# A change to a kernel

A Trainium2 kernel in Tile for eight cores. Each change is traced through the code before it is run; then its result is given, and at the end why.

## The inputs

From the reference program:

~~~python
D_MODEL = 1024
BATCH = 1
SEQ = 256
DEPTH = 2
DN_HEADS = 8
DN_DK = 128
DN_DV = 128
DN_CONV = 4
DN_CHUNK = 64
SB_HEADS = 8
SB_DH = 64
SB_BLOCK = 128
D_FF = 3584
N_EXPERTS = 8
TOP_K = 2
MOE_BLOCK = 128
EPS = 1e-6
N_DENSE = (DEPTH + 1) // 2
N_MOE = DEPTH // 2
N_BRANCH = 2
DN_QK = DN_HEADS * DN_DK
DN_V = DN_HEADS * DN_DV
SB_W = SB_HEADS * SB_DH
_WIDTHS = (2 * DN_QK + DN_V, DN_V, DN_HEADS, DN_HEADS, SB_W, SB_W, SB_W, N_BRANCH * D_MODEL)
IN_COLS = sum(_WIDTHS)
SPLIT_AT = tuple(int(s) for s in np.cumsum(_WIDTHS)[:-1])
kernel_name = "hybrid_deltanet_stickbreaking_moe_adaln"
_drawn_inputs = setup_float32
def setup_float32(seed: int = 0) -> dict:
    key = jax.random.key(0)
    ks = jax.random.split(key, 26)
    f32 = jnp.float32
    def nrm(k, shape, scale):
        return jax.random.normal(k, shape, f32) * scale
    L = DEPTH
    dt = jnp.exp(jax.random.uniform(ks[9], (L, DN_HEADS), f32, math.log(1e-3), math.log(1e-1)))
    return {
        "x": nrm(ks[0], (BATCH, SEQ, D_MODEL), 1.0),
        "c": nrm(ks[1], (BATCH, D_MODEL), 1.0),
        "ada_w": nrm(ks[2], (L, D_MODEL, 6 * D_MODEL), 0.5 * D_MODEL ** -0.5),
        "ada_b": nrm(ks[3], (L, 6 * D_MODEL), 0.02),
        "norm_mix": 1.0 + nrm(ks[4], (L, D_MODEL), 0.05),
        "norm_ffn": 1.0 + nrm(ks[5], (L, D_MODEL), 0.05),
        "w_in": nrm(ks[6], (L, D_MODEL, IN_COLS), D_MODEL ** -0.5),
        "conv_w": nrm(ks[7], (L, DN_CONV, 2 * DN_QK + DN_V), DN_CONV ** -0.5),
        "dn_a_log": jnp.log(jax.random.uniform(ks[8], (L, DN_HEADS), f32, 1.0, 16.0)),
        "dn_dt_bias": dt + jnp.log(-jnp.expm1(-dt)),
        "dn_out_norm": 1.0 + nrm(ks[10], (L, DN_DV), 0.05),
        "w_up_dn": nrm(ks[11], (L, DN_V, D_MODEL), DN_V ** -0.5),
        "w_up_sb": nrm(ks[12], (L, SB_W, D_MODEL), SB_W ** -0.5),
        "w_out": nrm(ks[13], (L, D_MODEL, D_MODEL), D_MODEL ** -0.5),
        "ffn_w1": nrm(ks[14], (N_DENSE, D_MODEL, D_FF), D_MODEL ** -0.5),
        "ffn_w3": nrm(ks[15], (N_DENSE, D_MODEL, D_FF), D_MODEL ** -0.5),
        "ffn_w2": nrm(ks[16], (N_DENSE, D_FF, D_MODEL), D_FF ** -0.5),
        "router_w": nrm(ks[17], (N_MOE, D_MODEL, N_EXPERTS), D_MODEL ** -0.5),
        "router_b": nrm(ks[18], (N_MOE, N_EXPERTS), 0.01),
        "moe_w1": nrm(ks[19], (N_MOE, N_EXPERTS, D_MODEL, D_FF), D_MODEL ** -0.5),
        "moe_w3": nrm(ks[20], (N_MOE, N_EXPERTS, D_MODEL, D_FF), D_MODEL ** -0.5),
        "moe_w2": nrm(ks[21], (N_MOE, N_EXPERTS, D_FF, D_MODEL), D_FF ** -0.5),
        "final_norm": 1.0 + nrm(ks[22], (D_MODEL,), 0.05),
    }
def setup_float32(seed=0):
    import zlib
    import numpy as np
    out = dict(_drawn_inputs(seed))
    spreads = {}
    factors = {'norm_mix': 2.989, 'dn_out_norm': 5.083, 'router_b': 32.734, 'norm_ffn': 4.529}
    for name, (base, spread) in spreads.items():
        noise = np.random.default_rng([zlib.crc32(name.encode()), seed]).standard_normal(out[name].shape)
        drawn = base * np.exp(spread * noise) if base else spread * noise
        out[name] = __import__('jax').numpy.asarray(drawn.astype(out[name].dtype))
    for name, factor in factors.items():
        out[name] = (out[name] * factor).astype(out[name].dtype)
    return out
def setup_inputs():
    return {k: jnp.asarray(v).astype(jnp.bfloat16) for k, v in setup_float32(0).items()}
~~~

## The kernel

This version passes the check below. Parts that the changes do not touch are left out, as marked.

~~~python
import numpy as np
import concourse.bass as bass
from concourse import mybir
ALL = ("core_a", "core_b", "hbm")
F32 = mybir.dt.float32
F16 = mybir.dt.float16
BF = mybir.dt.bfloat16
ALU = mybir.AluOpType
AF = mybir.ActivationFunctionType
AX = mybir.AxisListType
GROUPS = [list(range(8))]
EPS = 1e-6
LN_SET = "natural_log_exp_and_others"
SILU_SET = "silu_and_others"
NW = 962
C_K, C_Q, C_V, C_SV, C_BA, C_SQ, C_Z, C_GD, C_GS = 0, 128, 256, 384, 448, 450, 578, 706, 834
def input_shard_spec():
    return {
        "c": (None, ALL),
        "ada_w": (None, ALL, None),
        "norm_ffn": (None, ALL),
        "final_norm": (ALL,),
# ... lines 23 to 53 left out
N_TAB = 15
def kernel(tc, ins, outs):
    nc = tc.nc
    table = nc.inline_tensor(_tables())
    DEP = lambda cls: mybir.DependencyInfo(cls, mybir.DependencyReason.DATA)
    NOSYNC, SYNC = mybir.DependencyClass.NoSync, mybir.DependencyClass.Sync
# ... lines 60 to 62 left out
    psp = tc.psum_pool(name="psp", bufs=1)
    with sb as sb, sbw as sbw, bigp as big, psp as psp, tc.manual_schedule(engines={mybir.EngineType.SP}):
        rot = {"banks": list(range(8)), "i": 0}
        def bank(b, dt=F32):
            return psp.tile([128, 512 if dt == F32 else 1024], dt, name=f"ps{b}", tag=f"ps{b}")
        def ps(dt=F32):
            rot["i"] += 1
            return bank(rot["banks"][rot["i"] % len(rot["banks"])], dt)
        def S(shape, dt, name, tag=None):
            return sb.tile(shape, dt, name=name, tag=tag or name)
        CH = 8192
        A0, A1 = 14 * CH, 20 * CH
        reg = {"next": A0, "off": {}, "on": True}
        SZ = {F32: 4, F16: 2, BF: 2}
        def WO(shape, dt, name, tag=None, bufs=1):
            return sbw.tile(shape, dt, name=name, tag=tag or name, bufs=bufs)
        def RX(shape, name):
            t = sbw.tile([128, 8 * 258], F16, name=name, tag="rx", bufs=3)
            return t[0:shape[0], 0:8 * shape[2]].rearrange("p (r f) -> p r f", r=8)
        def W(shape, dt, name, bufs=1):
            if not reg["on"]:
                return WO(shape, dt, name)
            if name == "X" and name not in reg["off"]:
                reg["off"]["X"] = reg["next"]
                reg["next"] += 3072
            if name not in reg["off"]:
                size = (int(np.prod(shape[1:])) * SZ[dt] + 31) // 32 * 32
                reg["off"][name] = reg["next"]
                reg["next"] += size * bufs
                assert reg["next"] <= A1, (name, reg["next"] - A1)
            return big.tile(shape, dt, name=name, tag="A_" + name, offset=reg["off"][name], bufs=bufs)
        phase = {"pre": None, "insts": []}
        def act_phase(set_name):
            pre = nc.scalar.preload_act_table_set(set_name)
            for i in phase["insts"]:
                tc.add_manual_dep(pre.ins, i.ins.name, DEP(NOSYNC), reason="table order")
            phase["pre"], phase["insts"] = pre, []
        def act(out, in_, func, **kw):
            i = nc.scalar.activation(out, in_, func, **kw)
            if phase["pre"] is not None:
                tc.add_manual_dep(i.ins, phase["pre"].ins.name, DEP(NOSYNC), reason="table order")
            phase["insts"].append(i)
            return i
        act_phase(LN_SET)
        def bt(shape, dt, name, off):
            return big.tile(shape, dt, name=name, offset=off)
        w_in = [big.tile([128, 8, NW], BF, name=f"w_in{l}", tag="w_in", offset=12 * CH, bufs=1) for l in range(1)]
# ... lines 110 to 113 left out
        def ld(out, in_, gate=None):
            i = nc.sync.dma_start(out=out, in_=in_)
            if gate is not None:
                tc.add_manual_dep(i.ins, gate.ins.name, DEP(SYNC), reason="paced load")
            return i
# ... lines 119 to 124 left out
        xf = big.tile([128, 2, 1024], BF, name="xf", offset=A0)
# ... lines 126 to 128 left out
        V_AB, V_CW, V_NM, V_NF, V_FN, V_ON = 0, 12, 36, 38, 40, 41
        NV = 43
# ... lines 131 to 144 left out
        def w_in_dmas(l, gate=None):
            src = ins["w_in"][l].rearrange("(k p) c -> p k c", p=128)
            if l:
                w_in.append(big.tile([128, 8, NW], BF, name=f"w_in{l}", tag="w_in", offset=12 * CH, bufs=1))
# ... lines 149 to 154 left out
            def one(e):
                def go(gate=None):
                    if e is None:
                        ld(wb[:], src[:, :, 4096:4112], gate)
                        nc.gpsimd.tensor_copy(t[:, :, C_BA:C_BA + 2], wb[:].rearrange("p k (a h) -> p k a h", a=2)[:, :, :, bass.ds(pid, 1)].rearrange("p k a h -> p k (a h)"))
                    else:
                        ld(t[:, :, e[0]:e[0] + e[1]], src[:, :, bass.ds(e[2], e[1])], gate)
                return go
# ... lines 163 to 165 left out
            def a(gate=None):
                t = S([128, 8, 128], BF, f"wud{l}", "wud")
                ld(t[:], ins["w_up_dn"][l].rearrange("(k p) c -> p k c", p=128), gate)
                wud.append(t)
            def b(gate=None):
                t = S([64, 8, 128], BF, f"wus{l}", "wus")
                ld(t[:], ins["w_up_sb"][l].rearrange("(k p) c -> p k c", p=64), gate)
                wus.append(t)
            def c(gate=None):
                t = S([128, 8, 128], BF, f"wo{l}", "wo")
                ld(t[:], ins["w_out"][l].rearrange("(k p) c -> p k c", p=128), gate)
                wo.append(t)
            return [b, a, c]
        m1, m3, m2 = [], [], []
        def moe_dmas():
            r = []
            for i in range(7):
                for j, (lst, nm) in enumerate(((m1, "moe_w1"), (m3, "moe_w3"))):
                    for h in range(2):
                        def go(gate=None, i=i, j=j, lst=lst, nm=nm, h=h):
                            if h == 0:
                                lst.append(bt([128, 8, 512], BF, f"{nm}_{i}", (2 * i + j) * CH))
                            ld(lst[i][:, 4 * h:4 * h + 4, :], ins[nm][0, 0].rearrange("(k p) c -> p k c", p=128)[:, 4 * h:4 * h + 4, i * 512:(i + 1) * 512], gate)
                        r.append(go)
            return r
        def w2_dmas():
            r = []
            for i in range(7):
                for h in range(2):
                    def go(gate=None, i=i, h=h):
                        if h == 0:
                            m2.append(bt([128, 4, 1024], BF, f"moe_w2_{i}", (14 + i if i < 6 else 0) * CH))
                        ld(m2[i][:, 2 * h:2 * h + 2, :], ins["moe_w2"][0, 0].rearrange("(k p) c -> p k c", p=128)[:, i * 4 + 2 * h:i * 4 + 2 * h + 2, :], gate)
                    r.append(go)
            return r
        bulk = []
        def pump(n, gate=None):
            for _ in range(min(n, len(bulk))):
                bulk.pop(0)(gate)
# ... lines 205 to 207 left out
        T = lambda n: tab[:, n, :]
# ... lines 209 to 239 left out
        def build_diag(l):
            for i in range(12):
                (nc.gpsimd if l else nc.vector).tensor_scalar(diag[l][:, i, :], idbf[:], vec[:, V_CW + 12 * l + i:V_CW + 12 * l + i + 1], None, op0=ALU.mult)
# ... lines 243 to 257 left out
        def bcast(out, in_, pattern, kind="repeat"):
            with tc.collective(replica_groups=GROUPS, shared_outs=[out], sems=1) as cc:
                inc = cc.remote_dma_broadcast_einops(out, in_, remote_sem=cc.sems[0], **{kind: pattern})
                cc.wait_inc(cc.sems[0], inc, acquire=[out])
# ... lines 262 to 279 left out
        def make_wsc(l, which):
            nrm = V_NM + l if which == 0 else V_NF + l
            s = 1 if which == 0 else 4
            nc.vector.scalar_tensor_tensor(wsc[:, 2 * l + which:2 * l + which + 1], mods[l][:, s:s + 1], 1.0, vec[:, nrm:nrm + 1], op0=ALU.add, op1=ALU.mult)
# ... lines 284 to 291 left out
                nc.tensor.matmul(pad[:, o:o + 2], ada[0][:, j * 1024 + r * 128:j * 1024 + r * 128 + 128], cact[:], start=True, stop=True)
        snda = S([128, 16], F32, "snda")
        g_snda = nc.vector.reduce_sum(snda[:], pad[:, 0:32].rearrange("p (n e) -> p n e", e=2), axis=AX.X)
        rcva = S([128, 8, 16], F32, "rcva")
        bcast(rcva[:], snda[:], "R p f -> S p R f")
        ssq = S([128, 2], F32, "ssq")
        for t in range(2):
            junk = W([128, 1024], BF, "X")
            g_sq = act(junk[:], xf[:, t, :], AF.Square, accum_out=ssq[:, t:t + 1])
        ld(tab[:, 2:N_TAB, :], tsrc[:, 2:N_TAB, :], g_sq)
        for g in w0[3:5]:
            g(g_sq)
        nc.gpsimd.tensor_copy(trils[:], T(T_TRILS))
        ld(xb[:], ins["x"][0].rearrange("(t p) d -> p t d", p=128)[:, :, bass.ds(pid * 128, 128)], g_sq)
        for g in w0[5:]:
            g(g_sq)
        ld(ada[0][:, 2048:6144], ins["ada_w"][0, :, 2048:6144], g_sq)
        ld(ada[1][:], ins["ada_w"][1], g_sq)
        ld(rbb[:], ins["router_b"][:, :].broadcast_to([128, 8]))
        ld(rw[:], ins["router_w"][0])
        for g in up_dmas(0):
            g()
        ld(f1[:], ins["ffn_w1"][0].rearrange("(k p) c -> p k c", p=128))
        ld(f3[:], ins["ffn_w3"][0].rearrange("(k p) c -> p k c", p=128))
        ld(f2[:], ins["ffn_w2"][0].rearrange("(k p) c -> p k c", p=112))
        bulk += moe_dmas()
        pump(2)
        reda = S([128, 16], F32, "reda")
        nc.vector.reduce_sum(reda[:], rcva[:].rearrange("p r n -> p n r"), axis=AX.X)
        nc.vector.tensor_tensor(reda[:], reda[:], veca[:, 0:16], ALU.add)
        wsa = S([128, 8], F32, "wsa")
        nc.vector.scalar_tensor_tensor(wsa[:], reda[:, 8:16], 1.0, veca[:, 16:24], op0=ALU.add, op1=ALU.mult)
        ha0 = sbw.tile([128, 8 * 258], F16, name="ha0", tag="rx", bufs=3)[:].rearrange("p (r f) -> p r f", r=8)
        nc.vector.tensor_copy(ha0[:, :, 256:257].rearrange("p r o -> p (r o)"), reda[:, 0:8])
        for k in range(8):
            xk_ = pxT[k // 4][:, (k % 4) * 256:(k % 4) * 256 + 256]
            if k % 2:
                nc.vector.tensor_scalar(ha0[:, k, 0:256], xk_, wsa[:, k:k + 1], None, op0=ALU.mult)
            else:
                act(ha0[:, k, 0:256], xk_, AF.Copy, scale=wsa[:, k:k + 1])
        gates_ = {}
        def stats_part(n_extra=0, extra=None):
            sq = WO([128, 256], BF, "dg")
            act(sq[:], xs[:], AF.Square)
            p = ps()
            for t in range(2):
                nc.tensor.matmul(p[:, t:t + 1], sq[:, 128 * t:128 * t + 128], onesbf[:, 0:1], start=True, stop=True)
            if extra:
                extra(p)
            st = WO([128, 2 + n_extra], F32, f"sts{n_extra}")
            gates_["st"] = nc.vector.tensor_copy(st[:], p[:, 0:2 + n_extra])
            sa = WO([128, 8, 2 + n_extra], F32, f"sta{n_extra}")
            return st, sa
        def bcast2(out, in_, sa, st):
            with tc.collective(replica_groups=GROUPS, shared_outs=[out, sa], sems=2) as cc:
                i0 = cc.remote_dma_broadcast_einops(out, in_, remote_sem=cc.sems[0], repeat="R p f -> S p R f")
                i1 = cc.remote_dma_broadcast_einops(sa, st, remote_sem=cc.sems[1], repeat="R p f -> S p R f")
                cc.wait_inc(cc.sems[0], i0, acquire=[out])
                cc.wait_inc(cc.sems[1], i1, acquire=[sa])
        def stats_sum(sa, n):
            red = WO([128, n], F32, f"str{n}")
            gates_["red"] = nc.vector.reduce_sum(red[:], sa[:].rearrange("p r n -> p n r"), axis=AX.X)
            return red
        def send_h(l, which):
            pay = WO([128, 258], F16, "pay")
            i = 2 * l + which
            nc.vector.tensor_scalar(pay[:, 0:256], xs[:], wsc[:, i:i + 1], None, op0=ALU.mult)
            s = 0 if which == 0 else 3
            nc.vector.tensor_copy(pay[:, 256:258], mods[l][:, s:s + 1].to_broadcast([128, 2]))
            st, sa = stats_part()
            ha = RX([128, 8, 258], "ha")
            warm(14, pay[:, 0:256])
            bcast2(ha[:], pay[:], sa[:], st[:])
            paced(l, which)
            return ha, stats_sum(sa, 2)
        def mk_rb(red):
            p = ps()
            with tc.high_priority():
                for t in range(2):
                    nc.tensor.matmul(p[:, 128 * t:128 * t + 128], red[:, t:t + 1].to_broadcast([128, 128]), id32[:], start=True, stop=True)
            rb = WO([128, 256], F32, "rb")
            act(rb[:], p[:, 0:256], AF.Ln, scale=1.0 / 1024, bias=epsc[:, 0:1])
            act(rb[:], rb[:], AF.Exp, scale=-0.5)
            return rb
        def warm(n, src, alloc=None):
            p = (alloc or ps)()
            for _ in range(n):
                nc.tensor.matmul(p[:, 0:256], id16, src, start=True, stop=True)
        def paced(l, which):
            g = gates_["st"]
            if (l, which) == (0, 1):
                bulk[0:0] = w_in_dmas(1)
                pump(10, g)
                pump(1, g)
            elif (l, which) == (1, 0):
                for f in up_dmas(1):
                    f(g)
                pump(15, g)
        def weave(main, fill, have):
            held = False
            for n in main:
                if isinstance(n, str):
                    while n not in have:
                        next(fill)
                    continue
                for _ in range(n):
                    if not held:
                        held = next(fill, "hold") == "hold"
            for _ in fill:
                pass
        def rotator(banks):
            st = {"i": -1}
            def nxt(dt=F32):
                st["i"] += 1
                return bank(banks[st["i"] % len(banks)], dt)
            return nxt
        def mixer(l, hook=None):
            build_diag(l)
            if l == 0:
                ha, hl, red = ha0, None, ssq
            else:
                ha, red = send_h(l, 0)
                hl = None
            w = w_in[l]
            psi, psf, psw = rotator([0, 1, 2, 3]), rotator([4, 5, 6]), rotator([7])
            rb = mk_rb(red)
            rt = WO([128, 2], F32, "rt")
            act(rt[:], red[:], AF.Ln, scale=1.0 / 1024, bias=epsc[:, 0:1])
            act(rt[:], rt[:], AF.Exp, scale=-0.5)
            def proj(c0, n, alloc, fine=True):
                hl_ = hl if fine else None
                p = alloc()
                for k in range(8):
                    nc.tensor.matmul(p[0:n, 0:257], w[:, k, c0:c0 + n], ha[:, k, 0:257], start=(k == 0), stop=(k == 7 and hl_ is None))
                    yield 0.14
                    if hl_ is not None:
                        nc.tensor.matmul(p[0:n, 0:256], w[:, k, c0:c0 + n], hl[:, k, 0:256], start=False, stop=(k == 7))
                        yield 0.14
                return p
            def run(g):
                try:
                    while True:
                        next(g)
                except StopIteration as e:
                    return e.value
            def conv_pre(p, s):
                P = W([128, 260], F16, f"P{s}")
                sh = W([128, 1], F32, f"shw{s}")
                nc.vector.tensor_tensor(P[:, 3:259], p[:, 0:256], rb[:], ALU.mult)
                nc.vector.tensor_scalar(P[:, 0:3], p[:, 256:257].to_broadcast([128, 3]), -1.0, None, op0=ALU.mult)
                nc.vector.tensor_tensor(sh[:], p[:, 256:257], sumw[:, l, s:s + 1], ALU.mult)
                return P, sh
            def conv_mm(P, s, alloc):
                p2 = alloc()
                for i in range(4):
                    nc.tensor.matmul(p2[:, 0:256], diag[l][:, 3 * i + s, :], P[:, i:i + 256], start=(i == 0), stop=(i == 3))
                return p2
            def sig(dst, src):
                act(dst, src, AF.Exp, scale=-1.0)
                act(dst, dst, AF.Ln, bias=1.0)
                act(dst, dst, AF.Exp, scale=-1.0)
            def conv_post(p2, sh, nm, dt):
                xc = W([128, 256], F32, "xc" + nm)
                nc.vector.tensor_scalar(xc[:], p2[:, 0:256], sh[:, 0:1], -40.0, op0=ALU.add, op1=ALU.max)
                sg = W([128, 256], F32, "sg" + nm)
                sig(sg[:], xc[:])
                o = W([128, 256], dt, nm + "S")
                nc.vector.tensor_tensor(o[:], xc[:], sg[:], ALU.mult)
                return o
            out = {}
            Tt = [id16, id16]
            Ut = [id16, id16]
            E = W([128, 8], F32, "E")
            wsrc = tab[:, 0:2, :].rearrange("p a f -> p (a f)")
            def main():
                pk = run(proj(C_K, 128, psi))
                Pk, shk = conv_pre(pk, 1)
                pb = psi()
                p2k = None
                for t in (2, 0, 1):
                    if t == 1:
                        p2k = conv_mm(Pk, 1, psi)
                    for k in range(8):
                        lhs = ha[:, k, 128 * t:128 * t + 128] if t < 2 else ha[:, k, 256:257].to_broadcast([128, 128])
                        nc.tensor.matmul(pb[:, 66 * t:66 * t + 66], lhs, w[:, k, C_SV:C_SV + 66], start=(k == 0), stop=(k == 7))
                xck = W([128, 256], F32, "xck")
                nc.vector.tensor_scalar(xck[:], p2k[:, 0:256], shk[:, 0:1], -40.0, op0=ALU.add, op1=ALU.max)
                sgk = W([128, 256], F32, "sgk")
                sig(sgk[:], xck[:])
                shb = W([128, 66], F32, "shb")
                nc.vector.tensor_copy(shb[:], pb[:, 132:198])
                ub = W([128, 2, 66], F32, "ub")
                for t in range(2):
                    nc.vector.scalar_tensor_tensor(ub[:, t, :], pb[:, 66 * t:66 * t + 66], rt[:, t:t + 1], shb[:], op0=ALU.mult, op1=ALU.add)
                vsb = W([128, 2, 64], F16, "vsb")
                nc.gpsimd.tensor_copy(vsb[:], ub[:, :, 0:64])
                out["vsb_"] = vsb
                u = W([128, 4], F32, "u")
                nc.vector.tensor_scalar(u[:, 0:2], ub[:, :, 64:65].rearrange("p t c -> p (t c)"), -1.0, None, op0=ALU.mult)
                nc.vector.tensor_scalar(u[:, 2:4], ub[:, :, 65:66].rearrange("p t c -> p (t c)"), dt32[:, l:l + 1], None, op0=ALU.add)
                ua = W([128, 4], F32, "ua")
                act(ua[:], u[:], AF.Abs)
                act(ua[:], ua[:], AF.Exp, scale=-1.0)
                act(ua[:], ua[:], AF.Ln, bias=1.0)
                spu = W([128, 4], F32, "spu")
                nc.vector.scalar_tensor_tensor(spu[:], u[:], 0.0, ua[:], op0=ALU.max, op1=ALU.add)
                gl = W([128, 2], F32, "gl")
                nc.vector.tensor_scalar(gl[:], spu[:, 2:4], nA[:, l:l + 1], None, op0=ALU.mult)
                act(E[:, 0:2], spu[:, 0:2], AF.Exp, scale=-1.0)
                yield 2
                kS = W([128, 256], F32, "kS")
                nc.vector.tensor_tensor(kS[:], xck[:], sgk[:], ALU.mult)
                sqk = W([128, 256], BF, "sqk")
                act(sqk[:], kS[:], AF.Square)
                yield 1
                pnk = psi()
                nc.tensor.matmul(pnk[:, 0:256], onesbf[:], sqk[:], start=True, stop=True)
                pGB = bank(7)
                for t in range(2):
                    nc.tensor.matmul(pGB[:, 128 * t:128 * t + 128], gl[:, t:t + 1].to_broadcast([128, 128]), triu[:], start=True, stop=True)
                nc.tensor.matmul(pGB[:, 256:258], triu[:], gl[:], start=True, stop=True)
                G = W([128, 2], F32, "G")
                nc.vector.tensor_copy(G[:], pGB[:, 256:258])
                D = W([128, 2, 128], F32, "X")
                for t in range(2):
                    nc.vector.scalar_tensor_tensor(D[:, t, :], pGB[:, 128 * t:128 * t + 128], G[:, t:t + 1], T(T_CAPQ), op0=ALU.subtract, op1=ALU.min)
                rk = W([128, 256], F32, "rk")
                act(rk[:], pnk[:, 0:256], AF.Ln, bias=epsc[:, 0:1])
                act(rk[:], rk[:], AF.Exp, scale=-0.5)
                act(D[:], D[:], AF.Exp)
                kn = W([128, 256], F16, "nk")
                nc.vector.tensor_tensor(kn[:], kS[:], rk[:], ALU.mult)
                yield 2
                pkk = psi()
                for t in range(2):
                    s_ = slice(128 * t, 128 * t + 128)
                    nc.tensor.matmul(pkk[:, s_], kn[:, s_], kn[:, s_], start=True, stop=True)
                LT = W([128, 2, 128], F16, "LT")
                nc.vector.tensor_tensor(LT[:].rearrange("p t f -> p (t f)"), pkk[:, 0:256], D[:].rearrange("p t f -> p (t f)"), ALU.mult)
                LTm = W([128, 7, 2, 128], F16, "LTm")
                def mask(lv, eng):
                    eng.tensor_tensor(LTm[:, lv], LT[:], T(T_LV0 + lv).unsqueeze(1).broadcast_to([128, 2, 128]), ALU.mult)
                mask(0, nc.vector)
                mask(1, nc.vector)
                for lv in range(2, 7):
                    mask(lv, nc.gpsimd)
                out.update(kn=kn, D=D, G=G, pGB=pGB)
                yield 2
                pa = psi()
                T1 = W([128, 2, 128], F16, "A0")
                for t in range(2):
                    nc.tensor.matmul(pa[:, 128 * t:128 * t + 128], LTm[:, 0, t, :], id16, start=True, stop=True)
                for t in range(2):
                    nc.vector.scalar_tensor_tensor(T1[:, t, :], pa[:, 128 * t:128 * t + 128], E[:, t:t + 1], id16, op0=ALU.mult, op1=ALU.add)
                Tt[:] = [T1[:, 0, :], T1[:, 1, :]]
                yield 1
                for lv in range(1, 7):
                    pa = [psi(), psi()]
                    for t in range(2):
                        nc.tensor.matmul(pa[t][:, 0:128], LTm[:, lv, t, :], Tt[t], start=True, stop=True)
                    if lv > 1:
                        warm(1, wsrc, psw)
                    if lv < 3:
                        yield 1
                    A = [W([128, 128], F16, f"A_{t}") for t in range(2)]
                    nc.vector.tensor_scalar(A[0][:], pa[0][:, 0:128], E[:, 0:1], None, op0=ALU.mult)
                    act(A[1][:], pa[1][:, 0:128], AF.Copy, scale=E[:, 1:2])
                    if lv == 1:
                        pU = [bank(7), bank(6)]
                        U1 = W([128, 2, 128], F16, "U1")
                        for t in range(2):
                            nc.tensor.matmul(pU[t][:, 0:128], Tt[t], id16, start=True, stop=True)
                        nc.vector.tensor_copy(U1[:, 0, :], pU[0][:, 0:128])
                        act(U1[:, 1, :], pU[1][:, 0:128], AF.Copy)
                        Ut[:] = [U1[:, 0, :], U1[:, 1, :]]
                    last = lv == 6
                    pts = []
                    for t in range(2):
                        p = psi()
                        pts.append(p)
                        if not last:
                            nc.tensor.matmul(p[:, 0:128], id16, Tt[t], start=True, stop=False)
                        nc.tensor.matmul(p[:, 128:256], id16, Ut[t], start=last, stop=False)
                    yield 1
                    for t in range(2):
                        p = pts[t]
                        if not last:
                            nc.tensor.matmul(p[:, 0:128], Ut[t], A[t][:], start=False, stop=False)
                        nc.tensor.matmul(p[:, 128:256], A[t][:], Ut[t], start=False, stop=True)
                    Tn, Un = [], []
                    for t in range(2):
                        TU = W([128, 2, 128], F16, f"TU{t}", 2)
                        Tn.append(TU[:, 0, :])
                        Un.append(TU[:, 1, :])
                    if not last:
                        nc.vector.tensor_copy(Tn[0], pts[0][:, 0:128])
                        act(Tn[1], pts[1][:, 0:128], AF.Copy)
                    nc.vector.tensor_copy(Un[0], pts[0][:, 128:256])
                    act(Un[1], pts[1][:, 128:256], AF.Copy)
                    Tt[:], Ut[:] = Tn, Un
                    yield 1
                yield "bv"
                kn = out["kn"]
                bv, kd, QK, qd = out["bv"], out["kd"], out["QK"], out["qd"]
                pu = psi()
                nc.tensor.matmul(pu[:, 0:128], Ut[0], bv[:, 0, :], start=True, stop=True)
                u0 = W([128, 128], F16, "u0")
                nc.vector.tensor_copy(u0[:], pu[:, 0:128])
                pw = psi()
                nc.tensor.matmul(pw[:, 0:256], Ut[1], bv[:, 1:3, :].rearrange("p a f -> p (a f)"), start=True, stop=True)
                vw = W([128, 2, 128], F16, "vw")
                act(vw[:].rearrange("p a f -> p (a f)"), pw[:, 0:256], AF.Copy)
                warm(2, wsrc, psw)
                yield 1
                pS = psi()
                nc.tensor.matmul(pS[:, 0:128], kd[:], u0[:], start=True, stop=True)
                S1 = W([128, 128], F16, "S1")
                nc.vector.tensor_copy(S1[:], pS[:, 0:128])
                pM, po = psi(), psi()
                nc.tensor.matmul(pM[:, 0:128], id16, qd[:], start=True, stop=False)
                nc.tensor.matmul(pM[:, 0:128], vw[:, 1, :], QK[:, 1, :], start=False, stop=True)
                M1 = W([128, 128], F16, "M1")
                act(M1[:], pM[:, 0:128], AF.Copy)
                nc.tensor.matmul(po[:, 0:128], u0[:], QK[:, 0, :], start=True, stop=True)
                nc.tensor.matmul(po[:, 128:256], vw[:, 0, :], QK[:, 1, :], start=True, stop=False)
                warm(2, wsrc, psw)
                yield 1
                nc.tensor.matmul(po[:, 128:256], S1[:], M1[:], start=False, stop=True)
                sqo = W([128, 256], BF, "sqk")
                act(sqo[:], po[:, 0:256], AF.Square)
                warm(2, wsrc, psw)
                pr = psi()
                nc.tensor.matmul(pr[:, 0:256], onesbf[:], sqo[:], start=True, stop=True)
                ro = W([128, 256], F32, "rk")
                act(ro[:], pr[:, 0:256], AF.Ln, scale=1.0 / 128, bias=epsc[:, 1:2])
                act(ro[:], ro[:], AF.Exp, scale=-0.5)
                yield 1
                yield "zs"
                ot = W([128, 256], F32, "kS")
                nc.vector.tensor_tensor(ot[:], po[:, 0:256], out["zs"], ALU.mult)
                oT = W([128, 256], F16, "oT")
                g = nc.vector.tensor_tensor(oT[:], ot[:], ro[:], ALU.mult)
                yield "osb"
                oa = RX([128, 8, 256], "oa")
                osa, osb = out["osa"], out["osb"]
                with tc.collective(replica_groups=GROUPS, shared_outs=[osa[:], oa[:]], sems=2) as cc:
                    i0 = cc.remote_dma_broadcast_einops(osa[:], osb[:], remote_sem=cc.sems[0], repeat="R p f -> S p R f")
                    i1 = cc.remote_dma_broadcast_einops(oa[:], oT[:], remote_sem=cc.sems[1], repeat="R p f -> S p R f")
                    cc.wait_inc(cc.sems[0], i0, acquire=[osa[:]])
                    cc.wait_inc(cc.sems[1], i1, acquire=[oa[:]])
                pump(1, g)
                out["oa"] = oa
                warm(10 if hook else 16, wsrc, psw)
            gz = W([128, 3, 256], F32, "gz")
            sgz = W([128, 3, 256], F32, "sgz")
            shzs = [W([128, 1], F32, f"shz{j}") for j in range(3)]
            def gate_pre(j, p):
                shz = shzs[j]
                nc.vector.tensor_copy(shz[:], p[:, 256:257])
                nc.vector.tensor_tensor(gz[:, j, :], p[:, 0:256], rb[:], ALU.mult)
                nc.vector.tensor_scalar(gz[:, j, :], gz[:, j, :], shz[:, 0:1], -40.0, op0=ALU.add, op1=ALU.max)
            def pj(c0, p, k0, k1):
                for k in range(k0, k1):
                    nc.tensor.matmul(p[:, 0:257], w[:, k, c0:c0 + 128], ha[:, k, 0:257], start=(k == 0), stop=(k == 7))
            def exp1(d, x_):
                act(d, x_, AF.Exp, scale=-1.0)
            def ln1(d):
                act(d, d, AF.Ln, bias=1.0)
            def fill():
                pq = bank(4)
                pj(C_Q, pq, 0, 8)
                yield
                Pq, shq = conv_pre(pq, 0)
                pv = bank(5)
                pj(C_V, pv, 0, 8)
                yield
                p2v_P, shv = conv_pre(pv, 2)
                p2q = conv_mm(Pq, 0, lambda: bank(6))
                yield
                p = bank(4)
                pj(C_SQ, p, 0, 8)
                xcq = W([128, 256], F32, "xcq")
                nc.vector.tensor_scalar(xcq[:], p2q[:, 0:256], shq[:, 0:1], -40.0, op0=ALU.add, op1=ALU.max)
                yield
                sgq = W([128, 256], F32, "sgq")
                exp1(sgq[:], xcq[:])
                p2v = conv_mm(p2v_P, 2, lambda: bank(5))
                yield
                ln1(sgq[:])
                shs_ = W([128, 1], F32, "shq")
                nc.vector.tensor_copy(shs_[:], p[:, 256:257])
                tq = W([128, 256], F32, "sgv")
                nc.vector.tensor_tensor(tq[:], p[:, 0:256], rb[:], ALU.mult)
                pz = bank(6)
                pj(C_Z, pz, 0, 3)
                yield
                qk = W([128, 256], F16, "qk")
                act(qk[:], tq[:], AF.Identity, bias=shs_[:, 0:1])
                exp1(sgq[:], sgq[:])
                yield
                xcv = W([128, 256], F32, "xcv")
                nc.vector.tensor_scalar(xcv[:], p2v[:, 0:256], shv[:, 0:1], -40.0, op0=ALU.add, op1=ALU.max)
                pGB, G = out["pGB"], out["G"]
                xk = W([128, 1], F32, "xk")
                nc.vector.tensor_tensor(xk[:], pGB[:, 127:128], G[:, 0:1], ALU.subtract)
                act(E[:, 3:4], G[:, 1:2], AF.Exp)
                act(E[:, 2:3], xk[:], AF.Exp)
                pk2 = bank(4)
                nc.tensor.matmul(pk2[0:64, 0:256], id16[:, 64:128], qk[:], start=True, stop=True)
                pj(C_Z, pz, 3, 5)
                yield
                qS = W([128, 256], F32, "qS")
                nc.vector.tensor_tensor(qS[:], xcq[:], sgq[:], ALU.mult)
                sk = W([64, 256], F16, "sk")
                act(sk[:], pk2[0:64, 0:256], AF.Copy)
                nc.vector.tensor_scalar(E[:, 4:5], E[:, 3:4], E[:, 1:2], -1.0, op0=ALU.mult, op1=ALU.mult)
                eG1 = W([128, 128], F32, "eG1")
                act(eG1[:], pGB[:, 128:256], AF.Exp)
                pj(C_Z, pz, 5, 8)
                yield
                sgv = W([128, 256], F32, "sgv")
                exp1(sgv[:], xcv[:])
                nc.vector.tensor_copy(shzs[0][:], pz[:, 256:257])
                nc.vector.tensor_tensor(gz[:, 0, :], pz[:, 0:256], rb[:], ALU.mult)
                pzz = bank(5)
                nc.tensor.matmul(pzz[:, 0:256], sk[:, 0:128], qk[0:64, 0:256], start=True, stop=True)
                nc.tensor.matmul(pzz[:, 256:384], sk[:, 128:256], qk[0:64, 128:256], start=True, stop=True)
                yield
                sqq = W([128, 256], BF, "sqq")
                act(sqq[:], qS[:], AF.Square)
                zc = W([128, 384], F32, "zc")
                for o in (0, 256):
                    nc.vector.scalar_tensor_tensor(zc[:, o:o + 128], pzz[:, o:o + 128], 0.125, T(T_CAPLT), op0=ALU.mult, op1=ALU.add)
                yield
                ln1(sgv[:])
                nc.vector.tensor_scalar(zc[:, 128:256], pzz[:, 128:256], 0.125, None, op0=ALU.mult)
                pn2 = bank(4)
                nc.tensor.matmul(pn2[:, 0:256], onesbf[:], sqq[:], start=True, stop=True)
                pg = bank(6)
                pj(C_GS, pg, 0, 2)
                yield
                exp1(sgv[:], sgv[:])
                pj(C_GS, pg, 2, 5)
                yield
                za = W([128, 384], F32, "za")
                act(za[:], zc[:], AF.Abs)
                vS = W([128, 256], F16, "vS")
                nc.vector.tensor_tensor(vS[:], xcv[:], sgv[:], ALU.mult)
                pj(C_GS, pg, 5, 8)
                yield
                r = W([128, 256], F32, "rk")
                act(r[:], pn2[:, 0:256], AF.Ln, bias=epsc[:, 0:1])
                nc.vector.tensor_scalar(gz[:, 0, :], gz[:, 0, :], shzs[0][:, 0:1], -40.0, op0=ALU.add, op1=ALU.max)
                kn, D = out["kn"], out["D"]
                pvt = bank(5, F16)
                for t in range(2):
                    nc.tensor.transpose(pvt[:, 128 * t:128 * t + 128], vS[:, 128 * t:128 * t + 128], id16)
                for t in range(2):
                    nc.tensor.transpose(pvt[:, 256 + 128 * t:384 + 128 * t], kn[:, 128 * t:128 * t + 128], id16)
                yield
                act(r[:], r[:], AF.Exp, scale=-0.5)
                bv = W([128, 3, 128], F16, "bv")
                nc.vector.tensor_scalar(bv[:, 1, :], pvt[:, 128:256], E[:, 1:2], None, op0=ALU.mult)
                nc.vector.tensor_copy(shzs[2][:], pg[:, 256:257])
                nc.vector.tensor_tensor(gz[:, 2, :], pg[:, 0:256], rb[:], ALU.mult)
                yield
                act(za[:], za[:], AF.Exp, scale=-1.0)
                qn = W([128, 256], F16, "nq")
                nc.vector.tensor_tensor(qn[:], qS[:], r[:], ALU.mult)
                yield
                act(za[:], za[:], AF.Ln, bias=1.0)
                nc.vector.tensor_scalar(bv[:, 2, :], pvt[:, 384:512], E[:, 4:5], None, op0=ALU.mult)
                pkq = bank(4)
                for t in range(2):
                    s_ = slice(128 * t, 128 * t + 128)
# ... lines 767 to 776 left out
                QK = W([128, 2, 128], F16, "QK")
                nc.vector.tensor_tensor(QK[:].rearrange("p t f -> p (t f)"), pkq[:, 0:256], D[:].rearrange("p t f -> p (t f)"), ALU.mult)
                pcum = bank(6)
                nc.tensor.matmul(pcum[:, 0:128], trils[:], spz[:, 0:128], start=True, stop=True)
                nc.tensor.matmul(pcum[:, 256:384], trils[:], spz[:, 256:384], start=True, stop=True)
# ... lines 782 to 790 left out
                nc.vector.tensor_tensor(lz[:], lz[:], pcum[:, 0:384], ALU.subtract)
                p = bank(5)
                pj(C_GD, p, 0, 3)
                yield
# ... lines 795 to 799 left out
                vsb = out["vsb_"]
                pos = bank(4)
                nc.tensor.matmul(pos[0:64, 0:128], vsb[:, 0, :], at[:, 0:128], start=True, stop=True)
                nc.tensor.matmul(pos[0:64, 128:256], vsb[:, 0, :], at[:, 128:256], start=True, stop=False)
# ... lines 804 to 834 left out
            for h in range(8):
                nc.tensor.matmul(pyd[:, 0:256], wud[l][:, h, :], out["oa"][:, h, :], start=(h == 0), stop=(h == 7))
            md = W([128, 256], F32, "xck")
            nc.vector.tensor_tensor(md[:], sgz[:, 1, :], pyd[:, 0:256], ALU.mult)
            mm = W([128, 256], F16, "vS")
            g = nc.vector.tensor_tensor(mm[:], md[:], ms[:], ALU.add)
            ma = RX([128, 8, 256], "ma")
            bcast(ma[:], mm[:], "R p f -> S p R f")
            warm(12, mm[:])
            pump(1, g)
            pw = ps()
# ... lines 846 to 848 left out
        def reduce_scatter(part, l):
            rcv = RX([128, 8, 256], "rcv")
            warm(14, part[:, 7, :])
            bcast(rcv[:], part[:], "R p S f -> S p R f", "rearrange")
            p = ps()
            for r in range(8):
                nc.tensor.matmul(p[:, 0:256], id16, rcv[:, r, :], start=(r == 0), stop=(r == 7))
            nc.vector.scalar_tensor_tensor(xs[:], p[:, 0:256], mods[l][:, 5:6], xs[:], op0=ALU.mult, op1=ALU.add)
        def ffn():
# ... lines 858 to 861 left out
            for i in range(4):
# ... lines 863 to 870 left out
                nc.vector.tensor_copy(s1[:, 1:2], pp[1][0:112, 256:257])
                a1 = W([112, 256], F32, ("kS", "sgk")[i % 2])
                nc.vector.tensor_tensor(a1[:], pp[0][0:112, 0:256], rb[0:112, :], ALU.mult)
                g1 = W([112, 256], F32, ("qS", "sgq")[i % 2])
                act(g1[:], a1[:], AF.Silu, bias=s1[:, 0:1])
                a3 = W([112, 256], F32, ("xck", "xcv")[i % 2])
                nc.vector.tensor_tensor(a3[:], pp[1][0:112, 0:256], rb[0:112, :], ALU.mult)
                nc.vector.scalar_tensor_tensor(hid[:, i, :], a3[:], s1[:, 1:2], g1[:], op0=ALU.add, op1=ALU.mult)
# ... lines 879 to 894 left out
        def moe(sh2_all):
# ... lines 896 to 905 left out
            def extra(p):
                for t in range(2):
                    nc.tensor.matmul(p[:, 2 + 8 * t:10 + 8 * t], hu[:, 128 * t:128 * t + 128], rw[:], start=True, stop=True)
                rws = WO([128, 8], F32, "rws")
                i = nc.vector.tensor_scalar(rws[:], rw[:], mods[1][:, 3:4], None, op0=ALU.mult)
                tc.add_manual_dep(i.ins, g_hu.ins.name, DEP(NOSYNC), reason="late")
                nc.tensor.matmul(p[:, 18:26], ones32[:], rws[:], start=True, stop=True)
            st, sa = stats_part(24, extra)
            bcast2(sa[:], st[:], hBx, hb[:])
            rot["banks"] = [0, 1, 2, 3, 7]
            pp2 = [bank(i) for i in (4, 5, 6)]
            for p in pp2:
                nc.tensor.matmul(p[:], zer[:], tab[:, 0:4, :].rearrange("p a f -> p (a f)"), start=True, stop=True)
            warm(8, hb[:])
            w2b = w2_dmas()
            bulk[0:0] = w2b[0:4]
# ... lines 922 to 957 left out
            nc.tensor.matmul(pp[0:1, 2:3], onesbf[:, 0:1], mkb[:, 1:2], start=False, stop=True)
            warm(10, hb[:])
            cnt = WO([1, 1], mybir.dt.int32, "cnt")
            nc.vector.tensor_scalar(cnt[:], pp[0:1, 2:3], 1.0, None, op0=ALU.max)
# ... lines 962 to 978 left out
            hs = sbw.tile([128, 8 * 258], BF, name="hs", tag="rx", bufs=3)[:, 0:2048].rearrange("p (r f) -> p r f", r=8)
# ... lines 980 to 999 left out
            rot["banks"] = [7]
            po = [bank(i) for i in (0, 1, 2, 3, 7)]
            po_of = lambda d: po[4 if d == 7 else d // 2]
            nreg = nc.tensor.value_load(cnt[0:1, 0:1], min_val=1, max_val=256)
# ... lines 1004 to 1006 left out
            LAG = 12
            hq = [S([128, 4, 256], BF, f"hq{i}", t) for i, t in enumerate(("wud", "wus", "wo"))]
            def w2_mm(i, ds=range(8)):
                for d in ds:
                    nc.tensor.matmul(po_of(d)[:, 256 * (d % 2):256 * (d % 2) + 256].shape_from_register(shp), m2[i // 4][:, i % 4, 128 * d:128 * d + 128], hids[i].shape_from_register(shp), start=(i == 0 and (d % 2 == 0 or d == 7)), stop=(i == 27 and (d % 2 == 1 or d == 6)))
            for i in range(28):
# ... lines 1013 to 1020 left out
                else:
                    hd = sb.tile([128, 256], BF, name=f"mhid{i % 4}", tag=f"mhid{i % 4}")[:]
                g_hd = nc.vector.tensor_tensor(hd, g1[:], p[:, 256:512], ALU.mult)
                hids[i] = hd
                if 3 <= i < 8:
                    z = nc.vector.memset(po[i - 3][:], 0.0)
                    tc.add_manual_dep(z.ins, g_hd.ins.name, DEP(NOSYNC), reason="late")
# ... lines 1028 to 1110 left out
        def hook0(alloc):
            yield from ada_part([(0, s) for s in range(2, 6)] + [(1, s) for s in range(6)], "b", alloc)
            make_wsc(0, 1)
            make_wsc(1, 0)
            make_wsc(1, 1)
# ... lines 1116 to 1126 left out
~~~

## The check

Each version is built for the chip and then run in the instruction-level simulator with its race detector on. The run must end, and the outputs must be finite and agree with the reference within bounds. A version can fail by a data race, a semaphore race, a deadlock, NaN or inf, wrong values, a read of memory that it has not written, or a refusal by the build. The simulator fills memory that was never written with NaN and refuses most reads of bytes that still belong to an earlier tile. Tile gives a tile its slot at its first write; tiles of one tag take their slots in the order in which the code first writes them, while other ready work may be reordered; a deadlock over slots is found when the kernel is built.

## Change 1, to the kernel above

~~~diff
--- before.py
+++ after.py
@@ -489,21 +489,20 @@
                 u = W([128, 4], F32, "u")
                 nc.vector.tensor_scalar(u[:, 0:2], ub[:, :, 64:65].rearrange("p t c -> p (t c)"), -1.0, None, op0=ALU.mult)
                 nc.vector.tensor_scalar(u[:, 2:4], ub[:, :, 65:66].rearrange("p t c -> p (t c)"), dt32[:, l:l + 1], None, op0=ALU.add)
+                kS = W([128, 256], F32, "kS")
+                nc.vector.tensor_tensor(kS[:], xck[:], sgk[:], ALU.mult)
                 ua = W([128, 4], F32, "ua")
                 act(ua[:], u[:], AF.Abs)
                 act(ua[:], ua[:], AF.Exp, scale=-1.0)
                 act(ua[:], ua[:], AF.Ln, bias=1.0)
+                sqk = W([128, 256], BF, "sqk")
+                act(sqk[:], kS[:], AF.Square)
                 spu = W([128, 4], F32, "spu")
                 nc.vector.scalar_tensor_tensor(spu[:], u[:], 0.0, ua[:], op0=ALU.max, op1=ALU.add)
                 gl = W([128, 2], F32, "gl")
                 nc.vector.tensor_scalar(gl[:], spu[:, 2:4], nA[:, l:l + 1], None, op0=ALU.mult)
                 act(E[:, 0:2], spu[:, 0:2], AF.Exp, scale=-1.0)
                 yield 2
-                kS = W([128, 256], F32, "kS")
-                nc.vector.tensor_tensor(kS[:], xck[:], sgk[:], ALU.mult)
-                sqk = W([128, 256], BF, "sqk")
-                act(sqk[:], kS[:], AF.Square)
-                yield 1
                 pnk = psi()
                 nc.tensor.matmul(pnk[:, 0:256], onesbf[:], sqk[:], start=True, stop=True)
                 pGB = bank(7)
@@ -521,11 +520,12 @@
                 act(D[:], D[:], AF.Exp)
                 kn = W([128, 256], F16, "nk")
                 nc.vector.tensor_tensor(kn[:], kS[:], rk[:], ALU.mult)
-                yield 2
+                yield 3
                 pkk = psi()
                 for t in range(2):
                     s_ = slice(128 * t, 128 * t + 128)
                     nc.tensor.matmul(pkk[:, s_], kn[:, s_], kn[:, s_], start=True, stop=True)
+                warm(4, wsrc, psi)
                 LT = W([128, 2, 128], F16, "LT")
                 nc.vector.tensor_tensor(LT[:].rearrange("p t f -> p (t f)"), pkk[:, 0:256], D[:].rearrange("p t f -> p (t f)"), ALU.mult)
                 LTm = W([128, 7, 2, 128], F16, "LTm")
@@ -541,6 +541,7 @@
                 T1 = W([128, 2, 128], F16, "A0")
                 for t in range(2):
                     nc.tensor.matmul(pa[:, 128 * t:128 * t + 128], LTm[:, 0, t, :], id16, start=True, stop=True)
+                warm(4, wsrc, psi)
                 for t in range(2):
                     nc.vector.scalar_tensor_tensor(T1[:, t, :], pa[:, 128 * t:128 * t + 128], E[:, t:t + 1], id16, op0=ALU.mult, op1=ALU.add)
                 Tt[:] = [T1[:, 0, :], T1[:, 1, :]]
@@ -557,7 +558,7 @@
                     nc.vector.tensor_scalar(A[0][:], pa[0][:, 0:128], E[:, 0:1], None, op0=ALU.mult)
                     act(A[1][:], pa[1][:, 0:128], AF.Copy, scale=E[:, 1:2])
                     if lv == 1:
-                        pU = [bank(7), bank(6)]
+                        pU = [bank(7), bank(5)]
                         U1 = W([128, 2, 128], F16, "U1")
                         for t in range(2):
                             nc.tensor.matmul(pU[t][:, 0:128], Tt[t], id16, start=True, stop=True)
~~~

### Trace

1. The diff in order.
   - Hunk 1: `kS`, `sqk` and their two writers move above `yield 2`; `yield 1` goes.
   - Hunk 2: the `yield 2` after `kn` becomes `yield 3`; `warm(4, wsrc, psi)` follows the `pkk` products.
   - Hunk 3: a second `warm(4, wsrc, psi)` follows the `pa` products that feed `T1`.
   - Hunk 4: `pU[1]` moves from bank 6 to bank 5 (tag `ps5`).

2. Is every moved read preceded by its writer? `kS` reads `xck` and `sgk`; `xck` comes from `p2k` and `sig(sgk[:], xck[:])` ends well above. `sqk` reads `kS`, written on VectorE before it. `pnk` reads `sqk` and `kn` reads `kS`, both later. All the bytes exist under those names, and Tile places the cross-engine waits.

3. Do the arena offsets move out of range? In `W`, a name takes `reg["next"]` at first use. Old order after `u`: `ua`, `spu`, `gl` (32 bytes each), `kS` 1024, `sqk` 512. New order: `kS`, `ua`, `sqk`, `spu`, `gl`. Both total 1632 bytes, so names allocated later keep their offsets provided the fill names still come afterwards in the same order. `pnk` to `kn` now run after fill trip 2 instead of 3, so `G`, `X`, `rk`, `nk` are named before trip 3's `P2`, `shw2`; `X` is already placed by `junk`. That is a permutation of multiples of 32, with no growth.

4. Fill trips under `weave`. Old: 2+1+2 = 5 before `pkk`. New: 2+3 = 5. Then `yield 2` gives 7, the `yield 1` after `T1` gives 8, and the lv = 1 `yield 1` gives 9 before `pU`. Does any fill trip read `out` too early? `pGB, G = out["pGB"], out["G"]` is in trip 8, and `out.update(...)` runs after trip 5. It is set in time, as are `kn` and `D` later.

5. Shared tags across main and fill: `rk` is written by main, then by `r` late in fill, then by `ro`; the order is unchanged. `sqk` is followed by `sqo`, and `kS` by `ot`; neither order changes. `sgv` (`tq` in trip 6, `sgv` in trip 10) is untouched.

6. `psi` rotation over banks 0 to 3, new: `pk` 0, `pb` 1, `p2k` 2, `pnk` 3, `pkk` 0, warm 1, `pa` 2, warm 3, then lv 1 `pa` 0 and 1, `pts` 2 and 3. Every level takes four, so lv 2 to 6 repeat this. After lv 6: `pu` 0, `pw` 1, `pS` 2, `pM` 3, `po` 0, `pr` 1.
   Could a warm tile wait on something behind it? Warm in bank 1 waits for `pb`'s readers (`shb`, `ub`), all earlier. Warm in bank 3 waits for `pnk`'s reader, the first `rk` activation, which `kn` already needs. `LT` reads bank 0 and `T1` reads bank 2, neither touched by a warm. No cycle appears.
   `po` in bank 0 stays until `ot`, which needs `out["zs"]` from fill; printed fill uses banks 4, 5, 6. Lines 804 to 834 are left out.

7. Are the warm operands legal? `wsrc` is defined before `main`, and `warm(1, wsrc, psw)` already pairs it with `id16`. The output is `p[:, 0:256]` F32, 1024 bytes, inside one 2 KiB bank, as the Trainium skill's PSUM page requires. `start=True` clears that bank's bits only, and the warm tile has the bank to itself. No one reads it.

8. Bank 5 for `pU[1]`. Its tenants: `pv` (trip 2), `p2v` (trip 5), `pU[1]` (after trip 9), `pzz` (trip 10), `pvt` and the `p` of `C_GD` later. Is `p2v` still wanted when `pU[1]` is written? Its only reader, `xcv`, is in trip 8, so the slot frees without later work. `pzz` waits for `act(U1[:, 1, :], pU[1][:, 0:128], AF.Copy)`, whose values come from `T1` and `id16`; the `T1` chain needs nothing from `pzz`. The wait runs one way.
   The old choice, bank 6, held `pz`, completed in trip 9 and read in trip 10, after `pU` in code. That waited on VectorE reads independent of `pU[1]`, so it could be met; the new bank removes that wait. `pg` then follows `pz` directly.

9. Bank 7: `pGB` is written after trip 2 now; `eG1` reads it in trip 9, before `pU[0]` takes `bank(7)`. The warms through `psw` start at lv 2, after the `U1` copy is issued, and wait for it.

10. Weighing: no fault is found in the printed lines. The riskiest new access is the `pU[1]` write into bank 5; it is closed by `xcv` having read `p2v` in trip 8 and by `pzz` being first written in trip 10. The values computed are the same, only regrouped in time. The forecast is a pass.

Verdict before the run: it passes the check (chance of passing: 91 in 100).

### Result

The version passed the check.

## Why change 1 passed

A near version deadlocked:

~~~text
concourse.bass_interp.DeadlockException: Deadlock detected!
Tile ps7_518 (needed by I-521, InstMatmult from kernel.py::564) is waiting for a slot of tag 'ps7' (without tag= or offset=, a tile's tag is its name) of pool 'psp' (bufs=1); all of that tag's slots are held by ps7_416.
If the tiles on a line above must be live at the same time, raise bufs= for their tag or give some of them another tag.
Core 0, ins I-522, InstMatmult from kernel.py::564 deadlocked waiting for instruction I-521, InstMatmult from kernel.py::564 to start in instruction I-522
[cut]
~~~

From that version to this one:

~~~diff
--- before.py
+++ after.py
@@ -521,5 +521,5 @@
                 kn = W([128, 256], F16, "nk")
                 nc.vector.tensor_tensor(kn[:], kS[:], rk[:], ALU.mult)
-                yield 2
+                yield 3
                 pkk = psi()
                 for t in range(2):
~~~

The easiest place to break was bank 7. `pGB = bank(7)` is read last by `act(eG1[:], pGB[:, 128:256], AF.Exp)` in fill trip 9, and `pU = [bank(7), bank(5)]` takes the single `ps7` slot again at lv 1. Before `pU` the yields now run 2+3+2+1+1 = 9, so that read stands ahead of it. Removing `yield 1` after `sqk` took away a trip; `yield 3` puts it back.

The near version has 2+2+2+1+1 = 8. There `pU[0]` is asked for while `pGB` still has a reader in trip 9. The message says `ps7_518`, needed by I-521, waits for a slot held by `ps7_416`, and that I-522 waits for I-521 to start.

The cycle likely closes on ScalarE: `act(U1[:, 1, :], pU[1][:, 0:128], AF.Copy)` comes before `eG1` in code and needs I-522, which is behind I-521, which needs `eG1` to free the bank. The message is cut, so the `eG1` end is inferred. The rule is the message's: with bufs=1, a new tile of a tag needs the old one released.

Bank 5 also holds: `xcv` reads `p2v` in trip 8, before `pU[1]`.

On a chip. No chip run of this version is shown, and a pass in the simulator leaves that open.

The trace in hindsight. The forecast was right. Step 9 decided it, with step 4's count of 9: "`eG1` reads it in trip 9, before `pU[0]` takes `bank(7)`". It did not say that one trip fewer would close a cycle.

Step 3 is false where it says later names "keep their offsets" on the proviso that fill names come afterwards in the same order: `P0` and `shw0`, named in trip 2, formerly came between `gl` and `kS`. On the printed first use they now lie 1024+512 = 1536 bytes further on. The total is unchanged.

Step 6 left the `zs` side of bank 0 to left-out lines; the pass settles it for the simulator.

To carry over. When a yield is removed or moved in a woven main/fill pair, recount the fill trips before each reuse of a one-slot PSUM tag, and check that the old tile's last reader still comes before the new tile's first write.
